# A change to a kernel

A Trainium2 kernel in Tile. Each change is traced through the code before it is run; then its result is given, and at the end why.

## The inputs

From the reference program:

~~~python
D_MODEL = 1024
BATCH = 1
SEQ = 512
DEPTH = 1
MIX_W = D_MODEL
ATT_HEADS = 8
QK_NOPE = 64
QK_ROPE = 32
V_HEAD = 64
ATT_W = ATT_HEADS * V_HEAD
Q_RANK = D_MODEL // 2
KV_RANK = D_MODEL // 4
ROPE_THETA = 10000.0
Q_BLOCK = 128
CONV_CH = MIX_W - ATT_W
CONV_GROUPS = 8
CONV_K = 31
IN_W = Q_RANK + KV_RANK + QK_ROPE + 2 * CONV_CH
PEER_HEADS = 8
PEER_NKEYS = 128
PEER_EXPERTS = PEER_NKEYS * PEER_NKEYS
PEER_TOPK = 16
PEER_DK = 128
PEER_DK_HALF = PEER_DK // 2
PEER_BLOCK = 128
PLE_DIM = 256
EPS = 1e-6
kernel_name = "hymba_mla_conformer_peer_layer"
_drawn_inputs = setup_inputs
def setup_inputs(seed: int = 0) -> dict:
    key = jax.random.key(seed)
    ks = jax.random.split(key, 32)
    f = jnp.float32
    def nrm(k, shape, scale):
        return jax.random.normal(k, shape, f) * scale
    def gain(k, shape):
        return 1.0 + 0.02 * jax.random.normal(k, shape, f)
    L = DEPTH
    x = jax.random.normal(ks[0], (BATCH, SEQ, D_MODEL), f)
    p = jax.random.normal(ks[1], (DEPTH, BATCH, SEQ, PLE_DIM), f)
    offs = jax.random.randint(ks[2], (BATCH, 1), 0, 1024, dtype=jnp.int32)
    positions = offs + jnp.arange(SEQ, dtype=jnp.int32)[None, :]
    return {
        "x": x,
        "p": p,
        "positions": positions,
        "attn_norm": gain(ks[3], (L, D_MODEL)),
        "w_in": nrm(ks[4], (L, D_MODEL, IN_W), D_MODEL ** -0.5),
        "q_norm": gain(ks[5], (L, Q_RANK)),
        "w_uq": nrm(ks[6], (L, Q_RANK, ATT_HEADS * (QK_NOPE + QK_ROPE)), Q_RANK ** -0.5),
        "kv_norm": gain(ks[7], (L, KV_RANK)),
        "w_ukv": nrm(ks[8], (L, KV_RANK, ATT_HEADS * (QK_NOPE + V_HEAD)), KV_RANK ** -0.5),
        "conv_w": nrm(ks[9], (L, CONV_K, CONV_CH), CONV_K ** -0.5),
        "conv_b": nrm(ks[10], (L, CONV_CH), 0.02),
        "conv_ln_g": gain(ks[11], (L, CONV_CH)),
        "conv_ln_b": nrm(ks[12], (L, CONV_CH), 0.02),
        "attn_out_norm": gain(ks[13], (L, ATT_W)),
        "conv_out_norm": gain(ks[14], (L, CONV_CH)),
        "w_out": nrm(ks[15], (L, MIX_W, D_MODEL), MIX_W ** -0.5),
        "ffn_norm": gain(ks[16], (L, D_MODEL)),
        "peer_wq": nrm(ks[17], (L, D_MODEL, PEER_HEADS * PEER_DK), D_MODEL ** -0.5),
        "peer_keys": nrm(ks[18], (L, PEER_HEADS, 2, PEER_NKEYS, PEER_DK_HALF), PEER_DK_HALF ** -0.5),
        "peer_u": nrm(ks[19], (L, PEER_EXPERTS, D_MODEL), D_MODEL ** -0.5),
        "peer_v": nrm(ks[20], (L, PEER_EXPERTS, D_MODEL), (PEER_HEADS ** -0.5)),
        "pl_norm": gain(ks[21], (L, D_MODEL)),
        "pl_gate_w": nrm(ks[22], (L, D_MODEL, D_MODEL), D_MODEL ** -0.5),
        "pl_gate_b": nrm(ks[23], (L, D_MODEL), 0.02),
        "pl_proj": nrm(ks[24], (L, PLE_DIM, D_MODEL), PLE_DIM ** -0.5),
        "final_norm": gain(ks[25], (D_MODEL,)),
    }
def setup_inputs(seed=0):
    import zlib
    import numpy as np
    out = dict(_drawn_inputs(seed))
    spreads = {}
    factors = {'q_norm': 3.568,
     'kv_norm': 2.769,
     'conv_ln_g': 8.748,
     'conv_ln_b': 9.706,
     'attn_out_norm': 11.121,
     'conv_out_norm': 11.647,
     'ffn_norm': 10.704,
     'pl_norm': 64.0,
     'pl_gate_b': 64.0,
     'final_norm': 7.875}
    for name, (base, spread) in spreads.items():
        noise = np.random.default_rng([zlib.crc32(name.encode()), seed]).standard_normal(out[name].shape)
        drawn = base * np.exp(spread * noise) if base else spread * noise
        out[name] = __import__('jax').numpy.asarray(drawn.astype(out[name].dtype))
    for name, factor in factors.items():
        out[name] = (out[name] * factor).astype(out[name].dtype)
    return out
~~~

## The kernel

This version passes the check below. Parts that the changes do not touch are left out, as marked.

~~~python
import math
from contextlib import ExitStack
import concourse.bass as bass
import concourse.tile as tile
from concourse import mybir
from concourse.masks import make_identity
from concourse._compat import with_exitstack
F32 = mybir.dt.float32
F32R = mybir.dt.float32r
BF16 = mybir.dt.bfloat16
F16 = mybir.dt.float16
I32 = mybir.dt.int32
# ... lines 13 to 16 left out
PSUM = bass.MemoryType.PSUM
DRAM = bass.MemoryType.DRAM
P = 128
T = 512
NT = T // P
D = 1024
KD = D // P
QR = 512
KVR = 256
RP = 32
CC = 512
INW = QR + KVR + RP + 2 * CC
NH = 8
DN = 64
DV = 64
DQ = DN + RP
CK = 31
NK = 128
TOPK = 16
NSL = NH * TOPK
PLE = 256
EPS = 1e-6
NCAND = 80
TD = 3 * P
TCH = 16
NTC = TD // TCH
GCH = 8
RING = 17
AHEAD = 2
RBUF = 3
WBUF = 4
EARLY = 66
SPILL = EARLY - 15
GSC = 32768.0
OCH = 8
OG_ACT = 2
GBUF = 4
# ... lines 54 to 61 stand in the diff
         0.10000000149011612, 0.05623413249850273, 0.03162277489900589,
         0.017782794311642647, 0.009999999776482582, 0.005623413249850273,
         0.003162277629598975, 0.0017782794311642647, 0.0010000000474974513,
         0.000562341301701963, 0.0003162277571391314, 0.00017782794020604342]
TWO_PI = [6.28125, 0.00193023681640625, 5.066394805908203e-06, 3.968374517882012e-09]
INV_2PI = 0.15915493667125702
HALF_PI = 1.5707963705062866
MAGIC = 12582912.0
PI_LIM = 3.1415925
PV = {"attn_norm": (0, 8), "q_norm": (8, 4), "kv_norm": (12, 2), "conv_w": (14, 124),
      "conv_b": (138, 4), "mix_norm": (142, 8), "ffn_norm": (150, 8), "pl_norm": (158, 8)}
NPV = 166
@with_exitstack
def hymba_layer(ctx, tc, x, xT, p_t, pos, pvec, conv_ln_g, conv_ln_b, w_in, w_uq, w_ukv, w_out,
                ffn_norm, peer_wq, keys_t, u_tab, u_t, v_tab, gate_w, gate_b, proj_w, final_norm, out):
    nc = tc.nc
    const = ctx.enter_context(tc.tile_pool(name="const", bufs=1))
    stat = ctx.enter_context(tc.tile_pool(name="stat", bufs=4))
    identf = const.tile([P, P], F32, name="identf")
    make_identity(nc, identf)
    identb = const.tile([P, P], BF16, name="identb")
    nc.vector.tensor_copy(identb, identf)
    maskb = const.tile([P, P], BF16, name="maskb")
    nc.gpsimd.memset(maskb, 0.0)
    nc.gpsimd.affine_select(out=maskb, in_=maskb, pattern=[[-1, P]], compare_op=ALU.is_ge,
                            fill=-1e30, base=0, channel_multiplier=1)
    mhalf = const.tile([P, 1], F32, name="mhalf")
    nc.vector.memset(mhalf, -0.5)
    pv = const.tile([P, NPV], F32, name="pv")
    nc.sync.dma_start(pv, pvec)
    pos_i = const.tile([P, NT], I32, name="pos_i")
    nc.sync.dma_start(pos_i, pos)
    def gain(name, k):
        o, n = PV[name]
        return pv[:, o + k:o + k + 1]
    def rsqrt_mean(ss, n, name):
        v = stat.tile([P, 1], F32, name=name + "_v", tag="rs_v")
        nc.vector.tensor_scalar(v, ss, 1.0 / n, EPS, op0=ALU.mult, op1=ALU.add)
        r = stat.tile([P, 1], F32, name=name + "_r", tag=name)
        nc.gpsimd.tensor_tensor(r, v, mhalf, op=ALU.pow)
        return r
    def sumsq(src, width, junk_pool, name):
        ss = stat.tile([P, 1], F32, name=name, tag="ss")
        junk = junk_pool.tile([P, D], BF16, name="junk", tag="junk", bufs=1)
        nc.scalar.activation(junk[:, :width], src, AF.Square, accum_out=ss)
        return ss
    def split_hi(hi, src, g=None):
        if g is None:
            nc.scalar.activation(hi, src, AF.Copy)
        else:
            nc.scalar.activation(hi, src, AF.Copy, scale=g)
    def split_lo(lo, src, hi, g=None):
        nc.vector.scalar_tensor_tensor(lo, src, 1.0 if g is None else g, hi.bitcast(F32),
                                       op0=ALU.mult, op1=ALU.subtract)
    def split(hi, lo, src, g=None):
        split_hi(hi, src, g)
        split_lo(lo, src, hi, g)
    def mm3(ps, lh, ll, rh, rl, first, last):
        nc.tensor.matmul(ps, lh, rh, start=first, stop=False)
        nc.tensor.matmul(ps, lh, rl, start=False, stop=False)
        nc.tensor.matmul(ps, ll, rh, start=False, stop=last)
    mixp = ctx.enter_context(tc.tile_pool(name="mixp", bufs=1))
    wst = ctx.enter_context(tc.tile_pool(name="wst", bufs=RBUF))
    def rows(w, k, c0, c1):
        return w[k * P:(k + 2) * P, c0:c1].rearrange("(i p) n -> p i n", p=P)
    def wpair(srcs, n, gains):
        r = wst.tile([P, 2, 512], F32, name="wr2", tag="wr")
        hi = wst.tile([P, 2, 512], F32R, name="wh2", tag="wh", bufs=WBUF)
        lo = wst.tile([P, 2, 512], F32R, name="wl2", tag="wl", bufs=WBUF)
        o = 0
        for src in srcs:
            w = src.shape[-1]
            nc.sync.dma_start(r[:, :, o:o + w], src)
            o += w
        if gains is None:
            split(hi[:, :, :n], lo[:, :, :n], r[:, :, :n])
        else:
# ... lines 139 to 146 stand in the diff
            return psp.tile([P, 512], F32, name="bank", tag="bank")
        def bank4():
# ... lines 149 to 268 stand in the diff
            else:
                s = tmp.tile([P, NH, RP], F32, name="rsrc", tag="rsrc")
                s = s[:, :heads]
                nc.vector.tensor_scalar(s, src, scale, None, op0=ALU.mult)
            cb = cos_t[:, t:t + 1, :].to_broadcast([P, heads, 16])
            sb = sin_t[:, t:t + 1, :].to_broadcast([P, heads, 16])
            m = tmp.tile([P, NH, 16], F32, name="rm", tag="rm")
            m = m[:, :heads]
            m2 = tmp.tile([P, NH, 16], F32, name="rm2", tag="rm2")
            m2 = m2[:, :heads]
            x1, x2 = s[:, :, 0:16], s[:, :, 16:32]
            nc.vector.tensor_tensor(dst[:, :, 0:16], x1, cb, op=ALU.mult)
            nc.vector.tensor_tensor(m, x2, sb, op=ALU.mult)
            nc.vector.tensor_tensor(dst[:, :, 16:32], x2, cb, op=ALU.mult)
            nc.vector.tensor_tensor(m2, x1, sb, op=ALU.mult)
            nc.vector.tensor_tensor(dst[:, :, 0:16], dst[:, :, 0:16], m, op=ALU.subtract)
            nc.vector.tensor_tensor(dst[:, :, 16:32], dst[:, :, 16:32], m2, op=ALU.add)
        def tr_heads(src, h0, dst, t):
            pt = bank4()
            for j in range(4):
                nc.tensor.transpose(pt[:DQ, j], src[:, j], identf)
            nc.scalar.activation(dst[:DQ, h0:h0 + 4, t * P:(t + 1) * P], pt[:DQ], AF.Copy)
        kT = mid.tile([P, NH, T], F32, name="kT", tag="xh")
        vhl = mid.tile([P, NT, NH, 2, DV], F32R, name="vhl")
# ... lines 293 to 324 stand in the diff
            for c in range(4):
                nc.tensor.transpose(pt[:, c], src[:, c * P:(c + 1) * P], identf)
            split(hi[:, :, t * P:(t + 1) * P], lo[:, :, t * P:(t + 1) * P], pt)
        lng = mid.tile([P, CC], F32, name="lng")
        lnb = mid.tile([P, CC], F32, name="lnb")
        nc.sync.dma_start(lng, conv_ln_g.partition_broadcast(P))
        nc.sync.dma_start(lnb, conv_ln_b.partition_broadcast(P))
        def conv_branch(t):
            ct = bank4()
            for c in range(4):
                nc.tensor.transpose(ct[:, c], cacc[:, c, t * P:(t + 1) * P], identf)
            cf = ct.rearrange("p a b -> p (a b)")
            bs = stat.tile([P, 6], F32, name="bs", tag="bs")
            nc.vector.bn_stats(bs, cf)
            ba = stat.tile([P, 2], F32, name="ba", tag="ba")
# ... lines 340 to 350 stand in the diff
            rc = rsqrt_mean(sumsq(cn, CC, tmp, "ssc"), 4 * CC, "rc")
# ... lines 352 to 358 stand in the diff
            sp = bank()
            nc.tensor.matmul(sp[:, :nk], qT[:DQ, h, t * P:(t + 1) * P], kT[:DQ, h, :nk], start=True, stop=False)
            nc.tensor.matmul(sp[:, t * P:nk], identb, maskb, start=False, stop=True)
            mx = stat.tile([P, 1], F32, name="mx", tag="mx")
            nc.vector.tensor_reduce(mx, sp[:, :nk], axis=AX.X, op=ALU.max)
            nc.vector.tensor_scalar(mx, mx, -scale, None, op0=ALU.mult)
            pr = tmp.tile([P, 512], F32, name="prob", tag="f512", bufs=4)
            sm = stat.tile([P, 1], F32, name="sm", tag="sm")
            nc.scalar.activation(pr[:, :nk], sp[:, :nk], AF.Exp, bias=mx, scale=scale, accum_out=sm)
            rs = stat.tile([P, 1], F32, name="rs", tag="rs", bufs=6)
            nc.vector.reciprocal(rs, sm)
            return pr, rs
        def att_transpose(t, h, pr):
            pt = bank4()
            for j in range(t + 1):
                nc.tensor.transpose(pt[:, j], pr[:, j * P:(j + 1) * P], identf)
            ph = tmp.tile([P, 4, P], F32R, name="ph", tag="ph", bufs=3)
            pl = tmp.tile([P, 4, P], F32R, name="pl", tag="pl", bufs=3)
# ... lines 377 to 384 stand in the diff
                nc.tensor.matmul(av.rearrange("p a d -> p (a d)"), ph[:, j],
                                 vhl[:, j, h].rearrange("p a d -> p (a d)"), start=j == 0, stop=False)
                nc.tensor.matmul(av[:, 0], pl[:, j], vhl[:, j, h, 0], start=False, stop=j == t)
            nc.scalar.activation(att[:, h], av[:, 0], AF.Copy, scale=rs)
            nc.vector.scalar_tensor_tensor(att[:, h], av[:, 1], rs, att[:, h], op0=ALU.mult, op1=ALU.add)
            if h == NH - 1:
# ... lines 391 to 423 stand in the diff
    xnl = mixp.tile([P, KD, T], F32R, name="xnl", tag="mixl")
    dense = ExitStack()
    ps_a = dense.enter_context(tc.tile_pool(name="ps_a", bufs=2, space=PSUM))
    s8 = ExitStack()
    s8p = s8.enter_context(tc.tile_pool(name="s8p", bufs=4, side="right"))
    sc = [s8p.tile([P, 2 * NH, NK], F32, name=f"sc{t}", tag="s8") for t in range(NT)]
    with ExitStack() as fs:
        ps_mm = fs.enter_context(tc.tile_pool(name="ps_mm", bufs=4, space=PSUM))
        ps_tr = fs.enter_context(tc.tile_pool(name="ps_tr", bufs=2, space=PSUM))
        tmp = fs.enter_context(tc.tile_pool(name="tmp", bufs=2))
        mid = fs.enter_context(tc.tile_pool(name="mid", bufs=1))
        h1 = [acc0] + [mid.tile([P, D], F32, name=f"h1_{t}") for t in range(1, NT)]
        for t in range(NT):
            nc.sync.dma_start(h1[t], x[t * P:(t + 1) * P, :])
        for n in range(2):
            cs = slice(n * 512, (n + 1) * 512)
            ps = [ps_mm.tile([P, 512], F32, name="ops", tag="mm") for _ in range(NT)]
            for k2 in range(0, KD, 2):
                hi, lo = wpair([rows(w_out, k2, n * 512, n * 512 + 512)], 512,
                               [gain("mix_norm", k) for k in (k2, k2 + 1)])
                for i in range(2):
                    k = k2 + i
                    for t in range(NT):
                        mm3(ps[t], mixh[:, k, t * P:(t + 1) * P], mixl[:, k, t * P:(t + 1) * P], hi[:, i], lo[:, i],
# ... lines 448 to 471 stand in the diff
            if t:
                nc.sync.dma_start(hd[t], h1[t])
            rf = rsqrt_mean(sumsq(h1[t], D, tmp, "ssf"), D, "rf")
            xt = tmp.tile([P, D], F32, name="xt", tag="xt") if t else xn0
            nc.vector.scalar_tensor_tensor(xt, h1[t], rf, fng, op0=ALU.mult, op1=ALU.mult)
            for g in range(2):
                pt = ps_tr.tile([P, 4, P], F32, name="ttr", tag="tr")
                for c in range(4):
                    nc.tensor.transpose(pt[:, c], xt[:, (g * 4 + c) * P:(g * 4 + c + 1) * P], identf)
                split(xnh[:, g * 4:g * 4 + 4, t * P:(t + 1) * P], xnl[:, g * 4:g * 4 + 4, t * P:(t + 1) * P], pt)
        for g in range(2):
            kraw = mid.tile([P, 4, 2 * NK], F32, name="kraw", tag="kraw")
            nc.vector.memset(kraw, 0.0)
            nc.sync.dma_start(kraw[0:64, :, 0:NK], keys_t[0][:, g * 4:g * 4 + 4])
            nc.sync.dma_start(kraw[64:128, :, NK:], keys_t[1][:, g * 4:g * 4 + 4])
            kbh = mid.tile([P, 4, 2 * NK], F32R, name="kbh", tag="kbh")
            kbl = mid.tile([P, 4, 2 * NK], F32R, name="kbl", tag="kbl")
            split(kbh, kbl, kraw)
            qTh = mid.tile([P, 4, T], F32R, name="pqh", tag="pqh")
            qTl = mid.tile([P, 4, T], F32R, name="pql", tag="pql")
            ps = [ps_mm.tile([P, 512], F32, name="qps", tag="mm") for _ in range(4)]
            for k2 in range(0, KD, 2):
                hi, lo = wpair([rows(peer_wq, k2, g * 512, g * 512 + 512)], 512, None)
                for i in range(2):
                    k = k2 + i
                    for j in range(4):
                        mm3(ps[j], hi[:, i, j * P:(j + 1) * P], lo[:, i, j * P:(j + 1) * P], xnh[:, k], xnl[:, k],
                            k == 0, k == KD - 1)
            for j in range(4):
                split(qTh[:, j], qTl[:, j], ps[j])
            for t in (1, 2, 3, 0):
                for j in range(0, 4, 2):
                    h = g * 4 + j
                    ps = ps_mm.tile([P, 512], F32, name="sps", tag="mm")
                    for i in range(2):
                        mm3(ps[:, i * 256:(i + 1) * 256], qTh[:, j + i, t * P:(t + 1) * P],
                            qTl[:, j + i, t * P:(t + 1) * P], kbh[:, j + i], kbl[:, j + i], True, True)
                    nc.scalar.activation(sc[t][:, 2 * h:2 * h + 4].rearrange("p a n -> p (a n)"), ps, AF.Copy)
    acts = {}
    actp = dense.enter_context(tc.tile_pool(name="actp", bufs=RING))
    ready = {}
    def stage(key, src, shape):
        r = wst.tile(shape, F32, name="tr", tag="wr")
        nc.sync.dma_start(r, src)
        hi = wst.tile(shape, F32R, name="th", tag="wh", bufs=WBUF)
        lo = wst.tile(shape, F32R, name="tl", tag="wl", bufs=WBUF)
        split(hi, lo, r)
        ready[key] = (hi, lo)
# ... lines 520 to 522 left out
    def dense_act(e):
        hi, lo = ready.pop(("A", e))
        ps = ps_a.tile([P, TD], F32, name="aps", tag="a")
# ... lines 526 to 533 left out
    gat = dense.enter_context(tc.tile_pool(name="gat", bufs=GBUF))
    gact = gat.tile([P, NSL], F32, name="gact", bufs=1)
    def gathered():
        for s in range(NSL):
# ... lines 538 to 540 left out
            junk = gat.tile([P, D], BF16, name="gj", tag="gj", bufs=1)
# ... lines 542 to 554 left out
    with ExitStack() as fs:
        ps_g = fs.enter_context(tc.tile_pool(name="ps_g", bufs=4, space=PSUM))
        ps_tr = fs.enter_context(tc.tile_pool(name="ps_tr", bufs=2, space=PSUM))
        tmp = fs.enter_context(tc.tile_pool(name="tmp", bufs=1))
        ohp = fs.enter_context(tc.tile_pool(name="ohp", bufs=2))
        mid = fs.enter_context(tc.tile_pool(name="mid", bufs=1))
# ... lines 561 to 563 left out
        def topk(t):
# ... lines 565 to 640 left out
            pt = ps_tr.tile([P, 4, P], F32, name="str", tag="tr")
# ... lines 642 to 653 left out
            for c in range(P // TCH):
                stg = s8p.tile([P, NK, TCH], F32, name="stg", tag="s8")
                for c0 in range(0, TCH, OCH):
                    cs = slice(c * TCH + c0, c * TCH + c0 + OCH)
# ... lines 658 to 665 left out
                    for q in range(OG_ACT):
                        nc.scalar.activation(og[:, 0, :, q], o2[:, :, q], AF.Copy,
                                             scale=gs[:, cs.start + q:cs.start + q + 1])
# ... lines 669 to 671 left out
                    for q in range(0, OCH, 4):
# ... lines 673 to 676 left out
                        nc.scalar.activation(stg[:, :, c0 + q:c0 + q + 4].rearrange("p n t -> p t n"), gp, AF.Copy,
                                             scale=1.0 / GSC)
# ... lines 679 to 697 left out
        for _ in rt:
            pass
    s8.close()
    with ExitStack() as fs:
# ... lines 702 to 726 left out
        def dense_out(e, first, last):
            hi, lo = ready.pop(("V", e))
            ch, cl = ready.pop(("C", e))
            for b in range(3):
                bs = slice(b * P, (b + 1) * P)
                for n in range(2):
                    cs = slice(n * 512, (n + 1) * 512)
# ... lines 734 to 745 left out
        units = []
# ... lines 747 to 751 left out
        def prep(u):
            kind, i = u
# ... lines 754 to 761 left out
        for j, (kind, i) in enumerate(units):
# ... lines 763 to 770 left out
        for _ in gu:
# ... lines 772 to 779 left out
        def head(t, pool, tag):
# ... lines 781 to 783 left out
            for g in range(2):
                pt = pool.tile([P, 512], F32, name="hst", tag=tag).rearrange("p (a b) -> p a b", a=4)
# ... lines 786 to 791 left out
        def gate_mm(ps, t, k, w):
            hi, lo = w[k // 2]
# ... lines 794 to 803 left out
        for b in range(3):
            for n in range(2):
                cs = slice(n * 512, (n + 1) * 512)
                nc.vector.tensor_tensor(hrow[b + 1][:, cs], vps[b][n], hrow[b + 1][:, cs], op=ALU.add)
        vst.close()
        with ExitStack() as ts:
            ps_t = ts.enter_context(tc.tile_pool(name="ps_t", bufs=6, space=PSUM))
# ... lines 811 to 817 left out
            def finish(t, n, ps):
                cs = slice(n * 512, (n + 1) * 512)
# ... lines 820 to 841 left out
            for t in range(1, NT):
                pl = ps_t.tile([P, 512], F32, name="gpl", tag="t")
# ... lines 844 to 847 left out
def kernel(x, p, positions, attn_norm, w_in, q_norm, w_uq, kv_norm, w_ukv, conv_w, conv_b, conv_ln_g,
# ... lines 849 to 875 left out
    for name, v in ins.items():
        a = A(v)
        arrays["in_" + name] = a
        args.append(nc.dram_tensor("in_" + name, a.shape, mybir.dt.from_np(a.dtype), kind="ExternalInput").ap())
    args.append(nc.dram_tensor("out_y", (T, D), F32, kind="ExternalOutput").ap())
# ... lines 881 to 884 left out
~~~

## The check

Each version is built for the chip and then run in the instruction-level simulator with its race detector on. The run must end, and the outputs must be finite and agree with the reference within bounds. A version can fail by a data race, a semaphore race, a deadlock, NaN or inf, wrong values, a read of memory that it has not written, or a refusal by the build. The simulator fills memory that was never written with NaN and refuses most reads of bytes that still belong to an earlier tile. Tile gives a tile its slot at its first write; tiles of one tag take their slots in the order in which the code first writes them, while other ready work may be reordered; a deadlock over slots is found when the kernel is built. The race detector takes semaphore waits and drains, with what follows from them, as order. Queue order serves between TensorE's matmuls and transposes, except in the row-tile case below; on another engine it does not order a compute instruction's write after an earlier compute instruction's read, whatever the distance. It also counts as data races, when nothing orders them, two engines on one PSUM bank and 32-partition quadrant, reads included; two matmuls from different row tiles of one tiling mode into one bank and quadrant; and two Pool instructions in which different Q7 cores both read or both write the same 16 partitions, the cores being counted from each operand's start partition. A wait on an engine's compute instruction covers its earlier compute instructions. Most reads of SBUF or PSUM bytes last written under another tensor's name are refused, padding included.

## Change 1, to the kernel above

~~~diff
--- before.py
+++ after.py
@@ -54,8 +54,12 @@
 G_EARLY = 40
 G_FROM = 20
 N_ROUTE = 231
-CONV_PE = (3,)
-LN_AT = 6
+CONV_PE = (1,)
+TAPS = (9, 7, 7, 0)
+FILL = (2.5, 2.0, 1.5, 1.0)
+LAG_T = 2
+LAG_V = 3
+LN_AT = 24
 W_PAIR = 4.3
 W_SOLO = 1.9
 FREQS = [1.0, 0.5623413324356079, 0.3162277638912201, 0.17782793939113617,
@@ -139,8 +143,11 @@
             for i in range(2):
                 split(hi[:, i, :n], lo[:, i, :n], r[:, i, :n], gains[i])
         return hi, lo
+    dram = ctx.enter_context(tc.tile_pool(name="dram", bufs=1, space=DRAM))
+    ppd = dram.tile([NT, P, D], F32, name="ppd")
     with ExitStack() as fs:
-        psp = fs.enter_context(tc.tile_pool(name="psp", bufs=8, space=PSUM))
+        psp = fs.enter_context(tc.tile_pool(name="psp", bufs=7, space=PSUM))
+        psc = fs.enter_context(tc.tile_pool(name="psc", bufs=1, space=PSUM))
         tmp = fs.enter_context(tc.tile_pool(name="tmp", bufs=2))
         mid = fs.enter_context(tc.tile_pool(name="mid", bufs=1))
         def bank():
@@ -149,120 +156,142 @@
             return bank().rearrange("p (a b) -> p a b", a=4)
         xh = mid.tile([P, KD, T], F32R, name="xh", tag="xh")
         xl = mid.tile([P, KD, T], F32R, name="xl", tag="xl")
+        rx = []
         def load_x(k):
             r = wst.tile([P, 2, 512], F32, name="xraw", tag="wr")
             nc.sync.dma_start(r, rows(xT, k, 0, T))
             for i in range(2):
                 split(xh[:, k + i], xl[:, k + i], r[:, i])
-        rx = []
-        def x_stats():
-            for t in range(NT):
-                xr = tmp.tile([P, D], F32, name="xr", tag="xr", bufs=1)
-                nc.sync.dma_start(xr, x[t * P:(t + 1) * P, :])
-                rx.append(rsqrt_mean(sumsq(xr, D, tmp, f"ssx{t}"), D, f"rx{t}"))
-        def project(w, kn, spans, gname, ah, al, consume, before=None):
+        def x_stats(t):
+            xr = wst.tile([P, D], F32, name="xr", tag="wr")
+            nc.sync.dma_start(xr, x[t * P:(t + 1) * P, :])
+            rx.append(rsqrt_mean(sumsq(xr, D, tmp, f"ssx{t}"), D, f"rx{t}"))
+        waiting = []
+        def flush():
+            while waiting:
+                waiting.pop(0)()
+        def project(w, spans, gname, consume, before=None, after=None):
             n = sum(b - a for a, b in spans)
             ps = [bank() for _ in range(NT)]
-            for k2 in range(0, kn, 2):
+            for k2 in range(0, KD, 2):
                 if before:
                     before(k2)
                 hi, lo = wpair([rows(w, k2, a, b) for a, b in spans], n, [gain(gname, k2), gain(gname, k2 + 1)])
                 for i in range(2):
                     k = k2 + i
                     for t in range(NT):
-                        mm3(ps[t][:, :n], ah[:, k, t * P:(t + 1) * P], al[:, k, t * P:(t + 1) * P],
-                            hi[:, i, :n], lo[:, i, :n], k == 0, k == kn - 1)
-            if before:
-                x_stats()
+                        mm3(ps[t][:, :n], xh[:, k, t * P:(t + 1) * P], xl[:, k, t * P:(t + 1) * P],
+                            hi[:, i, :n], lo[:, i, :n], k == 0, k == KD - 1)
+                flush()
+                if after:
+                    after(k2)
             for t in range(NT):
-                consume(t, ps[t][:, :n])
+                waiting.append(consume(t, ps[t][:, :n]))
+        sin_t = mid.tile([P, NT, 16], F32, name="sin_t")
+        cos_t = mid.tile([P, NT, 16], F32, name="cos_t")
+        def rotary_tables():
+            pos_f = mid.tile([P, NT], F32, name="pos_f")
+            nc.vector.tensor_copy(pos_f, pos_i)
+            ang = mid.tile([P, NT, 16], F32, name="ang")
+            for i in range(16):
+                nc.vector.tensor_scalar(ang[:, :, i], pos_f, FREQS[i], None, op0=ALU.mult)
+            for dst, shift in ((sin_t, 0.0), (cos_t, 0.25)):
+                kt = mid.tile([P, NT, 16], F32, name="kt")
+                nc.vector.tensor_scalar(kt, ang, INV_2PI, shift, op0=ALU.mult, op1=ALU.add)
+                nc.vector.tensor_scalar(kt, kt, MAGIC, None, op0=ALU.add)
+                nc.vector.tensor_scalar(kt, kt, MAGIC, None, op0=ALU.subtract)
+                red = mid.tile([P, NT, 16], F32, name="red")
+                src = ang
+                for c in TWO_PI:
+                    nc.vector.scalar_tensor_tensor(red, kt, -c, src, op0=ALU.mult, op1=ALU.add)
+                    src = red
+                if shift:
+                    nc.vector.tensor_scalar(red, red, HALF_PI, None, op0=ALU.add)
+                nc.vector.tensor_scalar(red, red, PI_LIM, -PI_LIM, op0=ALU.min, op1=ALU.max)
+                nc.scalar.activation(dst, red, AF.Sin)
         yT = mid.tile([P, 4, CK - 1 + T], F32, name="yT")
         nc.vector.memset(yT[:, :, :CK - 1], 0.0)
         def use_glu(half):
             def use(t, ps):
-                y = tmp.tile([P, 256], F32, name="y", tag="y")
+                y = tmp.tile([P, 256], F32, name="y", tag="y", bufs=4)
                 nc.scalar.activation(y, ps[:, 256:], AF.Sigmoid, scale=rx[t])
                 nc.vector.scalar_tensor_tensor(y, ps[:, :256], rx[t], y, op0=ALU.mult, op1=ALU.mult)
-                pt = bank4()
-                for c in range(2):
-                    nc.tensor.transpose(pt[:, c], y[:, c * P:(c + 1) * P], identf)
-                nc.scalar.activation(yT[:, 2 * half:2 * half + 2, CK - 1 + t * P:CK - 1 + (t + 1) * P],
-                                     pt[:, :2], AF.Copy)
+                def turn():
+                    pt = bank4()
+                    for c in range(2):
+                        nc.tensor.transpose(pt[:, c], y[:, c * P:(c + 1) * P], identf)
+                    nc.scalar.activation(yT[:, 2 * half:2 * half + 2, CK - 1 + t * P:CK - 1 + (t + 1) * P],
+                                         pt[:, :2], AF.Copy)
+                return turn
             return use
-        A0 = QR + KVR + RP
-        for half in (1, 0):
-            c0 = half * 256
-            project(w_in, KD, [(A0 + c0, A0 + c0 + 256), (A0 + CC + c0, A0 + CC + c0 + 256)], "attn_norm",
-                    xh, xl, use_glu(half), before=load_x if half else None)
-        sin_t = mid.tile([P, NT, 16], F32, name="sin_t")
-        cos_t = mid.tile([P, NT, 16], F32, name="cos_t")
-        pos_f = mid.tile([P, NT], F32, name="pos_f")
-        nc.vector.tensor_copy(pos_f, pos_i)
-        ang = mid.tile([P, NT, 16], F32, name="ang")
-        for i in range(16):
-            nc.vector.tensor_scalar(ang[:, :, i], pos_f, FREQS[i], None, op0=ALU.mult)
-        for dst, shift in ((sin_t, 0.0), (cos_t, 0.25)):
-            kt = mid.tile([P, NT, 16], F32, name="kt")
-            nc.vector.tensor_scalar(kt, ang, INV_2PI, shift, op0=ALU.mult, op1=ALU.add)
-            nc.vector.tensor_scalar(kt, kt, MAGIC, None, op0=ALU.add)
-            nc.vector.tensor_scalar(kt, kt, MAGIC, None, op0=ALU.subtract)
-            red = mid.tile([P, NT, 16], F32, name="red")
-            src = ang
-            for c in TWO_PI:
-                nc.vector.scalar_tensor_tensor(red, kt, -c, src, op0=ALU.mult, op1=ALU.add)
-                src = red
-            if shift:
-                nc.vector.tensor_scalar(red, red, HALF_PI, None, op0=ALU.add)
-            nc.vector.tensor_scalar(red, red, PI_LIM, -PI_LIM, op0=ALU.min, op1=ALU.max)
-            nc.scalar.activation(dst, red, AF.Sin)
+        cacc = mid.tile([P, 4, T], F32, name="cacc")
+        def tap(c, j):
+            o = PV["conv_w"][0] + c * CK + j
+            return pv[:, o:o + 1]
+        def conv_dve():
+            for pair in ((2, 3), (0, 1)):
+                for j in range(CK):
+                    for c in pair:
+                        if c in CONV_PE:
+                            continue
+                        if j == 0:
+                            nc.vector.tensor_scalar(cacc[:, c], yT[:, c, 0:T], tap(c, 0), gain("conv_b", c),
+                                                    op0=ALU.mult, op1=ALU.add)
+                        else:
+                            nc.vector.scalar_tensor_tensor(cacc[:, c], yT[:, c, j:j + T], tap(c, j), cacc[:, c],
+                                                           op0=ALU.mult, op1=ALU.add)
+                        yield
+        def conv_pe():
+            for c in CONV_PE:
+                yh = mid.tile([P, CK - 1 + T], F32R, name="yh", tag="yh")
+                yl = mid.tile([P, CK - 1 + T], F32R, name="yl", tag="yl")
+                split(yh, yl, yT[:, c])
+                ps = psc.tile([P, T], F32, name="cps", tag="cps")
+                for j in range(CK):
+                    dh = tmp.tile([P, P], F32R, name="dh", tag="dh", bufs=3)
+                    dl = tmp.tile([P, P], F32R, name="dl", tag="dl", bufs=3)
+                    split(dh, dl, identf, tap(c, j))
+                    mm3(ps, dh, dl, yh[:, j:j + T], yl[:, j:j + T], j == 0, j == CK - 1)
+                    yield 0.64
+                nc.scalar.activation(cacc[:, c], ps, AF.Identity, bias=gain("conv_b", c))
+        conv = conv_dve()
+        def taps(n):
+            for _ in range(n):
+                next(conv, None)
         kpe = mid.tile([P, NT, RP], F32, name="kpe")
         rq, rkv = {}, {}
         lath = mixp.tile([P, KD, T], F32R, name="lath", tag="mixh")
         latl = mixp.tile([P, KD, T], F32R, name="latl", tag="mixl")
         def use_kv(t, ps):
-            kvf = tmp.tile([P, KVR], F32, name="kvf", tag="y")
+            kvf = tmp.tile([P, KVR], F32, name="kvf", tag="y", bufs=4)
             nc.scalar.activation(kvf, ps[:, :KVR], AF.Copy, scale=rx[t])
             nc.vector.tensor_scalar(kpe[:, t], ps[:, KVR:], rx[t], None, op0=ALU.mult)
-            rkv[t] = rsqrt_mean(sumsq(kvf, KVR, tmp, "sskv"), KVR, f"rkv{t}")
-            pt = bank4()
-            for c in range(2):
-                nc.tensor.transpose(pt[:, c], kvf[:, c * P:(c + 1) * P], identf)
-            split(lath[:, 4:6, t * P:(t + 1) * P], latl[:, 4:6, t * P:(t + 1) * P], pt[:, :2])
+            def turn():
+                rkv[t] = rsqrt_mean(sumsq(kvf, KVR, tmp, "sskv"), KVR, f"rkv{t}")
+                pt = bank4()
+                for c in range(2):
+                    nc.tensor.transpose(pt[:, c], kvf[:, c * P:(c + 1) * P], identf)
+                split(lath[:, 4:6, t * P:(t + 1) * P], latl[:, 4:6, t * P:(t + 1) * P], pt[:, :2])
+            return turn
         def use_q(t, ps):
             qf = tmp.tile([P, QR], F32, name="qf", tag="f512", bufs=4)
             nc.scalar.activation(qf, ps, AF.Copy, scale=rx[t])
-            rq[t] = rsqrt_mean(sumsq(qf, QR, tmp, "ssq"), QR, f"rq{t}")
-            pt = bank4()
-            for c in range(4):
-                nc.tensor.transpose(pt[:, c], qf[:, c * P:(c + 1) * P], identf)
-            split(lath[:, 0:4, t * P:(t + 1) * P], latl[:, 0:4, t * P:(t + 1) * P], pt)
-        project(w_in, KD, [(QR, QR + KVR + RP)], "attn_norm", xh, xl, use_kv)
-        project(w_in, KD, [(0, QR)], "attn_norm", xh, xl, use_q)
-        cacc = mid.tile([P, 4, T], F32, name="cacc")
-        def tap(c, j):
-            o = PV["conv_w"][0] + c * CK + j
-            return pv[:, o:o + 1]
-        for c in CONV_PE:
-            yh = mid.tile([P, CK - 1 + T], F32R, name="yh", tag="yh")
-            yl = mid.tile([P, CK - 1 + T], F32R, name="yl", tag="yl")
-            split(yh, yl, yT[:, c])
-            ps = bank()
-            for j in range(CK):
-                dh = tmp.tile([P, P], F32R, name="dh", tag="dh", bufs=3)
-                dl = tmp.tile([P, P], F32R, name="dl", tag="dl", bufs=3)
-                split(dh, dl, identf, tap(c, j))
-                mm3(ps, dh, dl, yh[:, j:j + T], yl[:, j:j + T], j == 0, j == CK - 1)
-            nc.scalar.activation(cacc[:, c], ps, AF.Identity, bias=gain("conv_b", c))
-        for j in range(CK):
-            for c in range(4):
-                if c in CONV_PE:
-                    continue
-                if j == 0:
-                    nc.vector.tensor_scalar(cacc[:, c], yT[:, c, 0:T], tap(c, 0), gain("conv_b", c),
-                                            op0=ALU.mult, op1=ALU.add)
-                else:
-                    nc.vector.scalar_tensor_tensor(cacc[:, c], yT[:, c, j:j + T], tap(c, j), cacc[:, c],
-                                                   op0=ALU.mult, op1=ALU.add)
+            def turn():
+                rq[t] = rsqrt_mean(sumsq(qf, QR, tmp, "ssq"), QR, f"rq{t}")
+                pt = bank4()
+                for c in range(4):
+                    nc.tensor.transpose(pt[:, c], qf[:, c * P:(c + 1) * P], identf)
+                split(lath[:, 0:4, t * P:(t + 1) * P], latl[:, 0:4, t * P:(t + 1) * P], pt)
+            return turn
+        A0 = QR + KVR + RP
+        def glu_spans(half):
+            c0 = A0 + half * 256
+            return [(c0, c0 + 256), (c0 + CC, c0 + CC + 256)]
+        project(w_in, glu_spans(1), "attn_norm", use_glu(1), before=load_x, after=lambda k: x_stats(k // 2))
+        rotary_tables()
+        project(w_in, glu_spans(0), "attn_norm", use_glu(0), after=lambda k: taps(TAPS[0]))
+        project(w_in, [(QR, QR + KVR + RP)], "attn_norm", use_kv, after=lambda k: taps(TAPS[1]))
+        project(w_in, [(0, QR)], "attn_norm", use_q, after=lambda k: taps(TAPS[2]))
         def rotate(dst, src, scale, t, heads):
             if scale is None:
                 s = src
@@ -293,32 +322,41 @@
         kro = mid.tile([P, NT, RP], F32, name="kro")
         for t in range(NT):
             rotate(kro[:, t:t + 1], kpe[:, t:t + 1], None, t, 1)
-        def use_ukv(c):
-            def use(t, ps):
-                kf = tmp.tile([P, 4, DQ], F32, name="kf", tag="kf")
-                nc.vector.tensor_copy(kf[:, :, DN:], kro[:, t:t + 1].to_broadcast([P, 4, RP]))
-                pr = ps.rearrange("p (h d) -> p h d", h=4)
-                nc.scalar.activation(kf[:, :, :DN], pr[:, :, :DN], AF.Copy, scale=rkv[t])
-                vh = vhl[:, t, c * 4:c * 4 + 4, 0]
-                nc.scalar.activation(vh, pr[:, :, DN:], AF.Copy, scale=rkv[t])
-                nc.vector.scalar_tensor_tensor(vhl[:, t, c * 4:c * 4 + 4, 1], pr[:, :, DN:], rkv[t],
-                                               vh.bitcast(F32), op0=ALU.mult, op1=ALU.subtract)
-                tr_heads(kf, c * 4, kT, t)
-            return use
         qT = mid.tile([P, NH, T], F32, name="qT", tag="xl")
-        def use_uq(c):
-            def use(t, ps):
-                qs = tmp.tile([P, 4, DQ], F32, name="qs", tag="kf")
-                pr = ps.rearrange("p (h d) -> p h d", h=4)
-                nc.scalar.activation(qs[:, :, :DN], pr[:, :, :DN], AF.Copy, scale=rq[t])
-                rotate(qs[:, :, DN:], pr[:, :, DN:], rq[t], t, 4)
-                tr_heads(qs, c * 4, qT, t)
-            return use
-        for c in range(2):
-            project(w_ukv, 2, [(c * 512, c * 512 + 512)], "kv_norm", lath[:, 4:6], latl[:, 4:6], use_ukv(c))
-            project(w_uq, 4, [(c * 384, c * 384 + 384)], "q_norm", lath, latl, use_uq(c))
-        mixh = mixp.tile([P, KD, T], F32R, name="mixh", tag="mixh")
-        mixl = mixp.tile([P, KD, T], F32R, name="mixl", tag="mixl")
+        def use_ukv(c, t, ps):
+            kf = tmp.tile([P, 4, DQ], F32, name="kf", tag="kf")
+            nc.vector.tensor_copy(kf[:, :, DN:], kro[:, t:t + 1].to_broadcast([P, 4, RP]))
+            pr = ps.rearrange("p (h d) -> p h d", h=4)
+            nc.scalar.activation(kf[:, :, :DN], pr[:, :, :DN], AF.Copy, scale=rkv[t])
+            vh = vhl[:, t, c * 4:c * 4 + 4, 0]
+            nc.scalar.activation(vh, pr[:, :, DN:], AF.Copy, scale=rkv[t])
+            nc.vector.scalar_tensor_tensor(vhl[:, t, c * 4:c * 4 + 4, 1], pr[:, :, DN:], rkv[t],
+                                           vh.bitcast(F32), op0=ALU.mult, op1=ALU.subtract)
+            return lambda: tr_heads(kf, c * 4, kT, t)
+        def use_uq(c, t, ps):
+            qs = tmp.tile([P, 4, DQ], F32, name="qs", tag="kf")
+            pr = ps.rearrange("p (h d) -> p h d", h=4)
+            nc.scalar.activation(qs[:, :, :DN], pr[:, :, :DN], AF.Copy, scale=rq[t])
+            rotate(qs[:, :, DN:], pr[:, :, DN:], rq[t], t, 4)
+            return lambda: tr_heads(qs, c * 4, qT, t)
+        made = set()
+        def units(c):
+            for kind, w, kn, n, gname, ko, use in (("kv", w_ukv, 2, 512, "kv_norm", 4, use_ukv),
+                                                   ("q", w_uq, 4, 384, "q_norm", 0, use_uq)):
+                ws = [wpair([rows(w, k, c * n, c * n + n)], n, [gain(gname, k), gain(gname, k + 1)])
+                      for k in range(0, kn, 2)]
+                for t in range(NT):
+                    ps = bank()[:, :n]
+                    for k in range(kn):
+                        hi, lo = ws[k // 2]
+                        mm3(ps, lath[:, ko + k, t * P:(t + 1) * P], latl[:, ko + k, t * P:(t + 1) * P],
+                            hi[:, k % 2, :n], lo[:, k % 2, :n], k == 0, k == kn - 1)
+                    turn = use(c, t, ps)
+                    flush()
+                    waiting.extend((turn, lambda key=(kind, c, t): made.add(key)))
+                    if t == NT - 1 and kind == "q":
+                        flush()
+                    yield kn * n * 3 / 2400
         scale = DQ ** -0.5
         def tr_split(src, hi, lo, t):
             pt = bank4()
@@ -340,11 +378,11 @@
             nc.vector.bn_aggr(ba, bs)
             rl = rsqrt_mean(ba[:, 1:2], 1, "rl")
             yield
-            cn = tmp.tile([P, CC], F32, name="cn", tag="cn")
+            cn = tmp.tile([P, CC], F32, name="cn", tag="cn", bufs=3)
             nc.vector.tensor_scalar(cn, cf, ba[:, 0:1], rl, op0=ALU.subtract, op1=ALU.mult)
             nc.vector.tensor_tensor(cn, cn, lng, op=ALU.mult)
             nc.vector.tensor_tensor(cn, cn, lnb, op=ALU.add)
-            th = tmp.tile([P, CC], F32, name="th", tag="th", bufs=1)
+            th = tmp.tile([P, CC], F32, name="th", tag="junk", bufs=1)
             nc.scalar.activation(th, cn, AF.Tanh, scale=0.5)
             yield
             nc.vector.scalar_tensor_tensor(cn, th, 1.0, cn, op0=ALU.add, op1=ALU.mult)
@@ -352,7 +390,7 @@
             yield
             nc.vector.tensor_scalar(cn, cn, rc, 0.5, op0=ALU.mult, op1=ALU.mult)
             yield
-            tr_split(cn, mixh[:, 4:8], mixl[:, 4:8], t)
+            yield cn
         atts = {}
         def att_scores(t, h):
             nk = (t + 1) * P
@@ -377,8 +415,8 @@
             split(ph[:, :t + 1], pl[:, :t + 1], pt[:, :t + 1])
             return ph, pl
         def att_values(t, h, ph, pl, rs):
-            if h == 0:
-                atts[t] = tmp.tile([P, NH, DV], F32, name="att", tag="att")
+            if t not in atts:
+                atts[t] = tmp.tile([P, NH, DV], F32, name="att", tag="att", bufs=4)
             att = atts[t]
             av = bank()[:, :2 * DV].rearrange("p (a d) -> p a d", a=2)
             for j in range(t + 1):
@@ -391,33 +429,69 @@
                 af = att.rearrange("p h d -> p (h d)")
                 ra = rsqrt_mean(sumsq(af, CC, tmp, "ssa"), CC, "ra")
                 nc.vector.tensor_scalar(af, af, ra, None, op0=ALU.mult)
-        items = [(t, h) for t in range(NT) for h in range(NH)]
+        def embedding():
+            pth, ptl = wpair([rows(p_t, 0, 0, T)], T, None)
+            for n in range(2):
+                hi, lo = wpair([rows(proj_w, 0, n * 512, n * 512 + 512)], 512, None)
+                for t in range(NT):
+                    ps = bank()
+                    for k in range(2):
+                        mm3(ps, pth[:, k, t * P:(t + 1) * P], ptl[:, k, t * P:(t + 1) * P], hi[:, k], lo[:, k],
+                            k == 0, k == 1)
+                    po = tmp.tile([P, 512], F32, name="po", tag="cn", bufs=3)
+                    nc.scalar.activation(po, ps, AF.Copy)
+                    nc.sync.dma_start(ppd[t, :, n * 512:n * 512 + 512], po)
+                    yield 1.28
+        def filler():
+            yield from units(0)
+            yield from units(1)
+            yield from conv_pe()
+            yield from embedding()
+        fill = filler()
+        items = [(t, h) for c in range(2) for t in range(NT) for h in range(c * 4, c * 4 + 4)]
         n_it = len(items)
         soft, tran = {}, {}
-        branch = [g for g in map(conv_branch, range(NT))]
+        branch = [conv_branch(t) for t in range(NT)]
+        credit = 0.0
         for s in range(n_it + 7):
             if s < n_it:
-                soft[s] = att_scores(*items[s])
-            if 0 <= s - 2 < n_it:
-                tran[s - 2] = att_transpose(*items[s - 2], soft[s - 2][0])
-            if 0 <= s - 3 < n_it:
-                i = s - 3
+                t, h = items[s]
+                while ("q", h // 4, t) not in made:
+                    next(fill)
+                soft[s] = att_scores(t, h)
+            if 0 <= s - LAG_T < n_it:
+                tran[s - LAG_T] = att_transpose(*items[s - LAG_T], soft[s - LAG_T][0])
+            credit += FILL[items[s][0]] if s < n_it else 0.0
+            while credit > 0:
+                w = next(fill, None)
+                if w is None:
+                    break
+                credit -= w
+            taps(TAPS[3])
+            if 0 <= s - LAG_V < n_it:
+                i = s - LAG_V
                 att_values(*items[i], *tran.pop(i), soft.pop(i)[1])
+            if s == LN_AT:
+                for _ in fill:
+                    pass
+                for _ in conv:
+                    pass
+                mixh = mixp.tile([P, KD, T], F32R, name="mixh", tag="mixh")
+                mixl = mixp.tile([P, KD, T], F32R, name="mixl", tag="mixl")
             if s >= LN_AT:
                 i = (s - LN_AT) // 5
-                if i < NT:
-                    next(branch[i], None)
-            if 0 <= s - 6 < n_it and items[s - 6][1] == NH - 1:
-                t = items[s - 6][0]
+                cn = next(branch[i], None) if i < NT else None
+                if cn is not None:
+                    tr_split(cn, mixh[:, 4:8], mixl[:, 4:8], i)
+            if 0 <= s - LAG_V - 3 < n_it and items[s - LAG_V - 3][1] == NH - 1:
+                t = items[s - LAG_V - 3][0]
                 tr_split(atts.pop(t).rearrange("p h d -> p (h d)"), mixh[:, 0:4], mixl[:, 0:4], t)
     hpool = ctx.enter_context(tc.tile_pool(name="hpool", bufs=1))
-    dram = ctx.enter_context(tc.tile_pool(name="dram", bufs=1, space=DRAM))
     acc0 = hpool.tile([P, D], F32, name="acc0")
     xn0 = hpool.tile([P, D], F32, name="xn0")
     hd = dram.tile([NT, P, D], F32, name="hd")
     gd = dram.tile([NTC, P, NK, TCH], F32, name="gd")
     ad = dram.tile([SPILL, P, TD], F32, name="ad")
-    ppd = dram.tile([NT, P, D], F32, name="ppd")
     pidx = hpool.tile([P, NSL], I32, name="pidx")
     pg0 = hpool.tile([P, NSL], F32, name="pg0")
     xnh = mixp.tile([P, KD, T], F32R, name="xnh", tag="mixh")
@@ -448,24 +522,6 @@
                             k == 0, k == KD - 1)
             for t in range(NT):
                 nc.vector.tensor_tensor(h1[t][:, cs], ps[t], h1[t][:, cs], op=ALU.add)
-        ph = mid.tile([P, 2, T], F32R, name="pTh", tag="pqh")
-        pl = mid.tile([P, 2, T], F32R, name="pTl", tag="pql")
-        pr = mid.tile([P, 2, T], F32, name="pTr", tag="kraw")
-        for k in range(2):
-            nc.sync.dma_start(pr[:, k], p_t[k * P:(k + 1) * P, :])
-        split(ph, pl, pr)
-        for n in range(2):
-            cs = slice(n * 512, (n + 1) * 512)
-            ps = [ps_mm.tile([P, 512], F32, name="pps", tag="mm") for _ in range(NT)]
-            hi, lo = wpair([rows(proj_w, 0, n * 512, n * 512 + 512)], 512, None)
-            for k in range(2):
-                for t in range(NT):
-                    mm3(ps[t], ph[:, k, t * P:(t + 1) * P], pl[:, k, t * P:(t + 1) * P], hi[:, k], lo[:, k],
-                        k == 0, k == 1)
-            for t in range(NT):
-                po = tmp.tile([P, 512], F32, name="po", tag="po")
-                nc.scalar.activation(po, ps[t], AF.Copy)
-                nc.sync.dma_start(ppd[t, :, cs], po)
         fng = mid.tile([P, D], F32, name="fng")
         nc.sync.dma_start(fng, ffn_norm.partition_broadcast(P))
         for t in range(NT):
~~~

### Trace

1. The diff, in order.
 - Constants: `CONV_PE = (1,)`, `TAPS`, `FILL`, `LAG_T`, `LAG_V` and `LN_AT = 24` (was 6).
 - The DRAM pool and `ppd` move up. PSUM becomes `psp` with 7 banks plus `psc` with 1.
 - `xr` moves to tag `wr`. `project` defers its transposes through `waiting`/`flush` and gains an `after` hook.
 - `y`/`kvf` take 4 slots. The convolution becomes the generators `conv_dve` and `conv_pe`; `units` and `embedding` become fillers.
 - `cn` takes 3 slots, `th` goes to tag `junk`, `att` takes 4 slots, and the branch ends in `yield cn`.
 - The items run head half by head half. `mixh`/`mixl` are created at `s == LN_AT`. The old `ppd` block leaves the next scope.

2. PSUM: is there room? 7 + 1 = 8 banks. A projection holds 4 banks, while the previous 4 are freed by `consume`, which only reads them into `y`, `kvf`, `kpe` or `qf`. The fourth new bank is the eighth tile of the tag and waits for the oldest old one, already consumed. `flush` then needs one bank at a time out of three. `cps` sits in its own bank, so its 31-tap accumulation is not disturbed by the `start=True` of other groups. This closes.

3. Deferred tiles: can a slot be overwritten before its transpose? Four `y` tiles wait for the next project's first `flush()`, before the next four are written. `qf` has 4 slots of `f512`; its turns run at the first unit's flush, before any `prob`. For `kf` with 2 slots, unit t+1 writes its tile, then `flush` transposes tile t, so two are live. No fault here.

4. Order of the taps: is `yT` written before it is read? For glu(0) at k2=0, `flush()` writes channels 2 and 3 before `after` runs `taps(9)`. Four calls give 36 taps. The kv project adds 28, reaching 64; pair (2,3) ends after 62, so channel 0 starts in the k2=6 call, and channels 0 and 1 were flushed at k2=0. The q project brings the count to 92 of 93. The rest drains at `s == LN_AT`, before `conv_branch` reads `cacc`. `conv_pe` is drained there too.

5. `lath` before `units(0)`: the kv turns flush in the q project, but the q turns flush only inside the first unit, after its matmuls. That first unit is kv, t=0, reading columns 4:6, which are written; the q columns 0:4 are written by that flush. `use_ukv` reads `rkv[t]`, which the kv turns have set. `use_uq` reads `rq[t]`, set by then. Closed.

6. `made`: for items (0, h), the `while` loop pulls units until ("q", 0, 0) is flushed, which happens in unit q t=1. For t=3 the explicit flush covers it. The kv units of the same half come earlier. Every key arrives.

7. Space: the change adds slots, so bytes per partition. const 1760; mixp 32768; wst 12288 + 2 × 16384 = 45056; mid about 76800 (xh/xl 32768, vhl 16384, yT 8672, cacc 8192, yh/yl 4352, lng/lnb 4096, tables and keys the rest). tmp: y 4096, f512 8192, dh/dl 3072, junk 2048, kf 3072, rm/rm2 2048, rsrc 2048, att 8192, cn 6144, ph/pl 12288, in all 51200. stat about 2880. The sum is about 210464. The Trainium skill's SBUF page gives about 208 KiB usable. It fits by about 2.3 KB, on the printed tiles.

8. `th` in tag `junk` with one slot: does it deadlock? Both tiles are 2048 bytes. h == 7 falls at items 19, 23, 27 and 31, so `sumsq` in `att_values` runs at s = 22, 26, 30 and 34. Branch 0 writes `th` at s=25 and reads it at s=26, after the `sumsq` of s=26 in program order. That `junk` waits for the release of `th`. The reader, `scalar_tensor_tensor(cn, th, ...)`, needs only `cn` and `th`, not that `junk`, so it stays ready work that may go ahead. No cycle follows; a small risk remains.

9. Are all four branches run? The loop is `for s in range(n_it + 7)`, with n_it = 2 × 4 × 4 = 32, so s goes from 0 to 38. Each branch needs five `next` calls: statistics; `cn` and `th`; square sum; scaling; `yield cn`. The index is `i = (s - LN_AT) // 5`.
 - s = 24 to 28: i = 0; at 28 `tr_split` writes mixh[:, 4:8, 0:128].
 - s = 29 to 33: i = 1; columns 128:256.
 - s = 34 to 38: i = 2; at 38 columns 256:384.
 - i = 3 would need s = 39 to 43. The last s is 38.
 With the former LN_AT of 6, branch 3 took s = 21 to 25, well inside the loop.

10. Does anything finish branch 3 later? The line after the loop's last `tr_split` is `hpool = ctx.enter_context(...)`, in unbroken diff context. The `for _ in fill` and `for _ in conv` drains touch only those generators. No other line advances `branch[3]`, so mixh[:, 4:8, 384:512] and the same part of `mixl` have no writer.

11. The attention half of the same tiles: `s - 6` must reach items 19, 23, 27 and 31, so s = 25, 29, 33 and 37, all after the creation of `mixh` at s=24 and all below 39. Columns 0:4 are complete for all t.

12. Who reads the missing part? The output projection runs `mm3(ps[t], mixh[:, k, t * P:(t + 1) * P], mixl[...], ...)` for every k up to 7 and every t up to 3. At k = 4, t = 3 it reads the unwritten columns. `mixh` shares its one slot with `lath`, tag `mixh`. `lath` had columns 4:6 written for t=3, so those bytes were last written under `lath`'s name; channels 6:8 were not written by `lath` at all. The read is of another tile's bytes, or of memory never written.

13. Forecast: the slot sharing in step 8 is only a possible build deadlock, and the rules let it resolve. The missing branch 3 is certain on every schedule and is met at the first output projection, before any output can be compared. The expected failure is a refused read of `mixh` at k=4, t=3.

Verdict before the run: it reads memory that it has not written, or goes out of bounds (chance of passing: 2 in 100).

### Result

The version read memory that it had not written, or went out of bounds.

~~~text
RuntimeError: Attempt to read data for sbuf tensor mixh_2436 (id: 454) accessed memory that's potentially conflicting with
  - lath_108 (line 263, id: 19)
~~~

## Trying a fix

Steps 9, 10 and 12 found it: `mixh_2436` (id 454) is read at the k=4, t=3 block, still holding bytes of `lath_108` (line 263, id 19). The loop bound must cover `LN_AT + 5 * NT` = 44 passes; raising it keeps `LN_AT = 24`.

~~~diff
--- before.py
+++ after.py
@@ -454,5 +454,5 @@
         branch = [conv_branch(t) for t in range(NT)]
         credit = 0.0
-        for s in range(n_it + 7):
+        for s in range(max(n_it + 7, LN_AT + 5 * NT)):
             if s < n_it:
                 t, h = items[s]
~~~

Passes 39 to 43 give branch 3 its five steps, so columns 384:512 of both `mixh` and `mixl` are written. The item stages are guarded by `s < n_it` and its shifted forms, and the fillers are spent by then. No tile tag or slot is added; the last attention `junk` falls at s = 34, before branch 3's `th`. What remains is a fault in the output projection or later that the refused read hid. Chance of passing: 88 in 100.

The patched version passed the check.

The run confirms that the longer bound closes the fault and that the later phases pass the check; the patched version was not run on a chip. Branch 3 now writes its columns, so the patch cures. No line of the change is taken back; passes 39 to 43 issue only branch 3's steps. A drain of `branch` after the loop would serve only if it also passed the yielded `cn` to `tr_split`, since `conv_branch` no longer writes `mixh` and `mixl` itself.

## Why change 1 failed

The rule comes from the check's statement: most reads of SBUF or PSUM bytes last written under another tensor's name are refused. Before the change `LN_AT = 6` gave the four branches s = 6 to 25, so the bound `n_it + 7` never limited them. By the code, a chip would be harmed too: for the last 128 tokens, the convolution half of the projection would read stale latents in chunks 4 and 5 and whatever chunks 6 and 7 held (not run).

The trace in hindsight. The forecast was right, by the real cause. Step 9 decided it, step 10 excluded a later writer, and step 12 named the shared `lath` slot. Recounted: 36 + 28 + 28 = 92 of 93 taps, 210464 bytes against about 208 KiB, and `sumsq` at s = 22, 26, 30 and 34. The failing run already settles step 7's narrow space margin and step 8's doubt over `junk`: the build found room and no deadlock, since the message is a refused read during the run. Step 7's `stat` figure is an estimate from the printed tags of this scope; the later tag `rf` of the same pool is not in it. The patched version's pass shows that there is room and no deadlock with the added passes as well.

To carry over. When work is spread over the trips of a pipelined loop and its start is moved later, count the calls each generator needs against the last trip, and look for a drain after the loop before its output tile is read.
